# A change to a kernel

A Trainium2 kernel in raw Bass. Each change is traced through the code before it is run; then its result is given, and at the end why.

## The inputs

From the reference program:

~~~python
D_MODEL = 1024
BATCH = 1
SEQ = 1024
DEPTH = 2
DEC_BATCH = 1
DEC_SEQ = 32
PAST_LEN = 512
CHUNK = 64
Q_BLOCK = 128
D_HEAD = 64
H_A = (D_MODEL // 2) // D_HEAD
B_WIDTH = D_MODEL // 2
G_B = 4
B_CHUNK = 128
H_C = (D_MODEL // 2) // D_HEAD
KV_C = max(1, H_C // 4)
H_IDX = 4
D_IDX = 64
TOPK_MAX = 256
D_D = D_MODEL // 2
CONV_W = 3
D_FF = 4 * D_MODEL
N_EVEN = (DEPTH + 1) // 2
N_ODD = DEPTH // 2
EPS = 1e-6
NEG = -1e30
EVEN_SPLITS = (H_A * D_HEAD, H_A * D_HEAD, H_A * D_HEAD, B_WIDTH, B_WIDTH)
ODD_SPLITS = (H_C * D_HEAD, KV_C * D_HEAD, KV_C * D_HEAD, H_IDX * D_IDX, D_IDX, H_IDX, D_D, D_D, D_D)
EVEN_IN = sum(EVEN_SPLITS)
ODD_IN = sum(ODD_SPLITS)
MIX_OUT = H_A * D_HEAD + B_WIDTH
kernel_name = 'hybrid_streaming_encoder_step'
_drawn_inputs = setup_inputs
def setup_inputs(seed: int = 0) -> dict:
    key = jax.random.key(seed)
    ks = iter(jax.random.split(key, 32))
    def nrm(shape, scale=1.0):
        return jax.random.normal(next(ks), shape, jnp.float32) * scale
    def gain(shape):
        return 1.0 + 0.05 * nrm(shape)
    return {
        'x_prompt': nrm((BATCH, SEQ, D_MODEL)),
        'x_sample': nrm((DEC_BATCH, DEC_SEQ, D_MODEL)),
        'cache_a_k': nrm((N_EVEN, DEC_BATCH, PAST_LEN, H_A, D_HEAD)),
        'cache_a_v': nrm((N_EVEN, DEC_BATCH, PAST_LEN, H_A, D_HEAD)),
        'cache_c_k': nrm((N_ODD, DEC_BATCH, PAST_LEN, KV_C, D_HEAD)),
        'cache_c_v': nrm((N_ODD, DEC_BATCH, PAST_LEN, KV_C, D_HEAD)),
        'cache_c_kidx': nrm((N_ODD, DEC_BATCH, PAST_LEN, D_IDX)),
        'state_d_conv': nrm((N_ODD, DEC_BATCH, CONV_W - 1, D_D)),
        'norm_mix_g': gain((DEPTH, D_MODEL)),
        'norm_ffn_g': gain((DEPTH, D_MODEL)),
        'w_in_even': nrm((N_EVEN, D_MODEL, EVEN_IN), D_MODEL ** -0.5),
        'gq_a': gain((N_EVEN, D_HEAD)),
        'gk_a': gain((N_EVEN, D_HEAD)),
        'g_b': gain((N_EVEN, B_WIDTH)),
        'ws_b': nrm((N_EVEN, G_B, B_CHUNK, B_CHUNK), B_CHUNK ** -0.5),
        'bs_b': gain((N_EVEN, G_B, B_CHUNK)),
        'w_out_even': nrm((N_EVEN, MIX_OUT, D_MODEL), MIX_OUT ** -0.5),
        'w_in_odd': nrm((N_ODD, D_MODEL, ODD_IN), D_MODEL ** -0.5),
        'gq_c': gain((N_ODD, D_HEAD)),
        'gk_c': gain((N_ODD, D_HEAD)),
        'conv_w_d': nrm((N_ODD, CONV_W, D_D), CONV_W ** -0.5),
        'w_out_odd': nrm((N_ODD, MIX_OUT, D_MODEL), MIX_OUT ** -0.5),
        'w_ffn1': nrm((DEPTH, D_MODEL, D_FF), D_MODEL ** -0.5),
        'w_ffn2': nrm((DEPTH, D_FF, D_MODEL), D_FF ** -0.5),
    }
def setup_inputs(seed=0):
    import zlib
    import numpy as np
    out = dict(_drawn_inputs(seed))
    spreads = {}
    factors = {'gq_a': 4.208, 'gq_c': 8.0}
    for name, (base, spread) in spreads.items():
        noise = np.random.default_rng([zlib.crc32(name.encode()), seed]).standard_normal(out[name].shape)
        drawn = base * np.exp(spread * noise) if base else spread * noise
        out[name] = __import__('jax').numpy.asarray(drawn.astype(out[name].dtype))
    for name, factor in factors.items():
        out[name] = (out[name] * factor).astype(out[name].dtype)
    return out
~~~

## The kernel

This version passes the check below. Parts that the changes do not touch are left out, as marked.

~~~python
from contextlib import ExitStack
import concourse.bass as bass
from concourse import mybir
F32 = mybir.dt.float32
F32R = mybir.dt.float32r
BF16 = mybir.dt.bfloat16
I32 = mybir.dt.int32
ALU = mybir.AluOpType
ACT = mybir.ActivationFunctionType
P = 128
D = 1024
KT = D // P
TP, TS = 1024, 32
NT = TP + TS
NTT = 9
NCH, CH = 3, NT // 3
FF = 4096
PAST = 512
PT = PAST // P
HD = 64
NH = 8
# ... lines 22 to 27 stand in the diff
EQ, EK, EV, EU, EVB = 0, 4, 8, 12, 16
OQ, OK, OV, OKI, OB, OC, OH = 0, 4, 5, 8, 9, 13, 17
NZ = 21
ODD_UNITS = [(768, 256), (1024, 68), (0, 256), (256, 256), (512, 256),
             (1092, 256), (1348, 256), (1604, 256), (1860, 256), (2116, 256), (2372, 256)]
U_EIN, U_EOUT, U_F0, U_OIN, U_OOUT, U_F1 = 0, 10, 14, 46, 57, 61
J_N0 = 0
J_EIN = 1
E_UNITS = [0, 2, 4, 7, 9, 11, 13, 16, 22, 25]
E_COLS = [2048, 2304, 1536, 1792, 0, 256, 512, 768, 1024, 1280]
E_SVB, E_SQ, E_RQ, E_SK, E_RK = 6, 15, 18, 24, 27
J_EOUT = J_EIN + 31
J_F0 = J_EOUT + 8
J_N2 = J_F0 + 160
J_OI = J_N2 + 1
J_OIN = J_OI + 3
J_OS = J_OIN + 16
J_OR = J_OIN + 20
J_OOUT = J_OR + 5
J_F1 = J_OOUT + 8
NCHUNK = FF // 256
TOPK = 256
TOPK_S = (PAST + TS) // 4
SCORE0 = [0, 0, 0] + [sum(P * (b + 1) for b in range(2, n)) for n in range(3, 9)]
SC_S = sum(P * (b + 1) for b in range(2, 8))
def tok(i):
    return i * P, (P if i < 8 else TS)
def build_encoder(nc, dram):
    ctx = ExitStack()
    with ctx:
# ... lines 58 to 60 left out
        def sem(name):
            return ctx.enter_context(nc.semaphore(name))
        ZB = NT * 4
# ... lines 64 to 68 left out
        Z = at("Z", o_z, [P, NZ, NT])
        xT = at("xT", o_z, [P, KT, NT])
        hid = at("hid", o_h + 4 * ZB, [P, 2, 2, 2, NT], F32R)
        hnf = at("hnf", o_z + KT * ZB, [P, 4, NT])
        rbuf = at("rbuf", o_h + 12 * ZB, [P, 2, NT])
        hz = at("hz", o_z + KT * ZB, [P, 6, 2, NT], F32R)
        sqt = at("sqt", o_z + 20 * ZB, [P, NT])
        h = at("h", o_h, [P, KT, 2, NT], F32R)
        sq = at("sq", o_h, [P, KT, NT])
# ... lines 78 to 80 left out
        rstd = at("rstd", o_e, [P, NT])
# ... lines 82 to 86 left out
        wi = at("wi", o_f + 1824, [P, NTT, 4])
        bs_ = at("bs_", o_f + 1984, [P, 8, 8])
# ... lines 89 to 94 left out
        r_k = at("r_k", o_e + 5760, [P, NT])
# ... lines 96 to 101 left out
        pair = [at(f"pair{i}", o, [P, 2, QC]) for i, o in enumerate((o_e + 13952, o_z + 20 * ZB, o_e + 5760))]
        zs = [abuf2[:, 0, :], abuf2[:, 1, :], abuf2[:, 2, :], abuf[:, 8, :], pair[0][:, 0, :], pair[0][:, 1, :]]
        sp = [pair[1][:, 0, :], pair[1][:, 1, :], pair[2][:, 0, :], pair[2][:, 1, :]]
        tri_r, ctri_r, ident_r, dneg_r = (at(n, o_e + 11904 + 512 * i, [P, P], F32R)
                                          for i, n in enumerate(("tri_r", "ctri_r", "ident_r", "dneg_r")))
        qpa = at("qpa", o_z + EV * ZB, [P, 2, 2, NT])
# ... lines 108 to 117 left out
        score = at("score", o_e, [P, SC_S + PAST + TS])
        PS = ctx.enter_context(nc.psum_tensor("PS", [P, 8, 512], F32))
        def psz(j):
            s = 3 * (j % 2)
            return PS[:, s:s + 3, 0:CH]
        def tri3(a):
            return a.rearrange("p (c n) -> p c n", c=NCH)
        spill = nc.dram_tensor("x_spill", [P, KT * NT], F32).ap()
# ... lines 126 to 128 left out
        job_done = sem("job_done")
        set_free = [sem("set_free0"), sem("set_free1")]
# ... lines 131 to 157 left out
        class Chain:
            def __init__(self, eng, s):
                self.eng, self.s, self.n, self.loop = eng, s, 0, 0
            def link(self, ins):
                self.mark(ins)
                self.sync()
            def mark(self, ins):
                self.n += 1
                ins.then_inc(self.s, 1)
            def sync(self):
                self.eng.wait_ge(self.s, self.n + self.loop)
            def begin(self, i, per):
                self.loop, self.first, self.per = i * per, self.n, per
            def end(self, times):
                assert self.n == self.first + self.per
                self.n, self.loop = self.first + self.per * times, 0
        def evacuated(eng, j, dj2=0):
            eng.wait_ge(set_free[j % 2], j // 2 + 1 + dj2)
        def out_start(eng, dst, src, **kw):
            eng.dma_start(dst, src, **kw).then_inc(out_dma, 16)
# ... lines 178 to 186 left out
        def gemm_tile(pe, j, slot, nk, wcol, wstep, m, rhs, dj2=0, blk=None):
            if j >= 2:
                pe.wait_ge(set_free[j % 2], j // 2 + dj2)
            out = psz(j)
            for k in range(nk):
                if blk is not None:
                    tile_ready(pe, blk, k)
                for n, (a, b) in enumerate(((0, 0), (0, 1), (1, 0))):
# ... lines 195 to 198 left out
            mm.then_inc(job_done, 1)
        def ffn_h(k, b):
            return hz[:, k, b, :] if k < 6 else h[:, k - 6, b, :]
        def gemm_in_unit(pe, u, j, widths=(P, P), du=0, dj2=0, blk=None, rhs=lambda k, b: h[:, k, b, :]):
            pe.wait_ge(w_split, u + 1 + du)
            for t, m in enumerate(widths):
                gemm_tile(pe, j + t, u % 2, KT, t * P, 256, m, rhs, dj2,
                          blk if t == 0 else None)
        def pe_ffn(pe, u0, j0, blkh, c0, times):
# ... lines 208 to 214 left out
            pe.matmul(PS[:, 6, 0:TS], ones[:, :], rstd[:, TP:NT], start=True, stop=True).then_inc(ss_done, 1)
# ... lines 216 to 225 left out
            with pe.Fori(0, 7) as i:
# ... lines 227 to 230 left out
        def act_ffn(act, ch, j0, c0, times):
            for i, (b, c, n) in enumerate(((6, 0, 512), (7, 512, 512), (6, TP, TS))):
                act.wait_ge(ss_done, 3 * (times - 1) + i + 1)
                act.activation(rstd[:, c:c + n], PS[:, b, 0:n], ACT.Sqrt, bias=eps[:, 0:1],
                               scale=1.0 / D).then_inc(rt_done, 1)
            def up(c, dj2=0, dt=0):
                j = j0 if c == 0 else j0 + 2 + 10 * (c - 1)
                for t in range(2):
# ... lines 239 to 243 left out
                    act.activation(hid[:, c % 2, t, 0, :], x, ACT.Copy).then_inc(hhi_done, 1)
            up(0)
            with act.Fori(0, 7) as i:
# ... lines 247 to 249 left out
        def dve_ffn(dve, ch, j0, c0, times):
            dve.wait_ge(rt_done, 3 * times)
            ch.link(dve.reciprocal(rstd[:, :], rstd[:, :]))
            def up(c, dj2=0, dj=0, dt=0):
                j = j0 if c == 0 else j0 + 2 + 10 * (c - 1)
                for t in range(2):
                    n = c0 + 2 * c + t
                    dve.wait_ge(job_done, j + t + 1 + dj)
                    dve.scalar_tensor_tensor(tri3(rbuf[:, t, :]), psz(j + t), 0.0, tri3(rstd[:, :]), ALU.max,
                                             ALU.mult).then_inc(set_free[(j + t) % 2], 1)
                    dve.wait_ge(hhi_done, n + 1 + dt)
                    dve.tensor_tensor(hid[:, c % 2, t, 1, :], rbuf[:, t, :], hid[:, c % 2, t, 0, :].bitcast(F32),
                                      ALU.subtract).then_inc(hid_ready, 1)
            def down(c, dj2=0, dj=0):
                j = j0 + 2 + 10 * c + (2 if c < 15 else 0)
                for m in range(KT):
                    dve.wait_ge(job_done, j + m + 1 + dj)
                    dve.tensor_tensor(tri3(xT[:, m, :]), psz(j + m), tri3(xT[:, m, :]),
                                      ALU.add).then_inc(set_free[(j + m) % 2], 1)
            up(0)
            with dve.Fori(0, 7) as i:
# ... lines 271 to 284 left out
        def act_pre_ffn(act, n):
            for k in range(KT):
# ... lines 287 to 293 left out
                if k == 6:
                    act.wait_ge(job_done, {1: J_F0, 3: J_F1}[n])
                g = GAIN[n] + k
                act.activation(ffn_h(k, 0), xT[:, k, :], ACT.Copy, scale=gv[:, g:g + 1]).then_inc(hi_done, 1)
        def dve_pre_ffn(dve, n, j0):
            dve.wait_ge(x_back, 16 * (n // 2 + 1))
            for k in range(KT):
                dve.wait_ge(job_done, j0 + k + 1)
                dve.tensor_tensor(tri3(xT[:, k, :]), psz(j0 + k), tri3(xT[:, k, :]),
                                  ALU.add).then_inc(set_free[(j0 + k) % 2], 1)
                g = GAIN[n] + k
                dve.wait_ge(hi_done, 8 * NBLK[n] + k + 1)
                dve.scalar_tensor_tensor(ffn_h(k, 1), xT[:, k, :], gv[:, g:g + 1], ffn_h(k, 0).bitcast(F32),
                                         ALU.mult, ALU.subtract).then_inc(h_ready, 1)
                dve.wait_ge(sq_done, 8 * (n - 1) + k + 1)
                if k >= 1:
                    if k >= 2:
                        dve.wait_ge(ss_add, 7 * (n // 2) + k - 1)
                    dve.tensor_tensor(rstd[:, :], rstd[:, :], sqt[:, :], ALU.add).then_inc(ss_add, 1)
# ... lines 313 to 315 left out
        def act_x_sums(act):
            act.wait_ge(xss_set, 1)
            for i in range(NTT):
                m = tok(i)[1]
                act.wait_ge(x_in[i], 16)
                act.activation(xsq[0:m, i, :], xtok[0:m, i, :], ACT.Square,
                               accum_out=xss[0:m, 0, i:i + 1]).then_inc(xss_done, 1)
            act.wait_ge(xss_done, NTT)
            act.activation(xss[:, 1, :], xss[:, 0, :], ACT.Sqrt, bias=eps[:, 0:1], scale=1.0 / D).then_inc(xss_done, 1)
        def dve_x_diag(dve, ch):
            dve.wait_ge(xss_done, NTT + 1)
            ch.link(dve.reciprocal(xss[:, 0, :], xss[:, 1, :]))
            for i in range(NTT):
                dve.tensor_scalar(diag[:, i, :], ident[:, :], xss[:, 0, i:i + 1], None, ALU.mult).then_inc(xd_done, 1)
        def pe_x_spread(pe):
            pe.wait_ge(xd_done, NTT)
            d = diag[:, :, :].rearrange("p i n -> p (i n)")
            for c in range(NCH):
                mm = pe.matmul(psz(J_N0)[:, c, :], ones[:, :], d[:, c * CH:(c + 1) * CH], start=True, stop=True)
            mm.then_inc(job_done, 1)
        def act_norm(act, n):
            j = NJOB[n]
            if n == 0:
                act.wait_ge(xT_ready, NTT)
                act.dma_start(spill, xT[:, :, :].rearrange("p k n -> p (k n)")).then_inc(spilled, 16)
                act.wait_ge(job_done, j + 1)
                act.activation(tri3(rstd[:, :]), psz(j), ACT.Copy).then_inc(set_free[j % 2], 1)
            else:
# ... lines 344 to 347 left out
                act.wait_ge(job_done, j + 1)
                act.activation(tri3(rstd[:, :]), psz(j), ACT.Sqrt, bias=eps[:, 0:1],
                               scale=1.0 / D).then_inc(set_free[j % 2], 1)
            for k in range(KT):
                act.wait_ge(hf_done, 4 * n + k + 1)
                act.activation(h[:, k, 0, :], hnf[:, k % 4, :], ACT.Copy).then_inc(hi_done, 1)
        def pe_norm(pe, n):
            j = NJOB[n]
            pe.wait_ge(set_free[j % 2], j // 2)
            for k in range(KT):
                pe.wait_ge(sq_done, 8 * (n - 1) + k + 1)
                for c in range(NCH):
                    mm = pe.matmul(psz(j)[:, c, :], ones[:, :], sq[:, k, c * CH:(c + 1) * CH],
                                   start=(k == 0), stop=(k == KT - 1))
            mm.then_inc(job_done, 1)
        def dve_norm(dve, ch, n):
            evacuated(dve, NJOB[n])
            if n > 0:
                ch.link(dve.reciprocal(rstd[:, :], rstd[:, :]))
            g0 = GAIN[n]
            for k in range(KT + 1):
                if k < KT:
                    if k >= 4:
                        tile_ready(dve, NBLK[n], k - 4)
                    dve.scalar_tensor_tensor(hnf[:, k % 4, :], xT[:, k, :], gv[:, g0 + k:g0 + k + 1], rstd[:, :],
                                             ALU.mult, ALU.mult).then_inc(hf_done, 1)
                if k % 2:
                    dve.wait_ge(hi_done, 8 * NBLK[n] + k)
                    dve.tensor_tensor(h[:, k - 1, 1, :], hnf[:, (k - 1) % 4, :], h[:, k - 1, 0, :].bitcast(F32),
                                      ALU.subtract).then_inc(h_ready, 1)
        def pool_norm(pool, n):
            for k in range(1, KT, 2):
                pool.wait_ge(hi_done, 8 * NBLK[n] + k + 1)
                pool.tensor_tensor(h[:, k, 1, :], hnf[:, k % 4, :], h[:, k, 0, :].bitcast(F32),
                                   ALU.subtract).then_inc(h_odd, 1)
        def act_mix(act, b, slots, done, count, stored, bytes_):
            act.wait_ge(done, count)
# ... lines 385 to 387 left out
            for k, s in enumerate(slots):
                act.activation(h[:, k, 0, :], Z[:, s, :], ACT.Copy).then_inc(hi_done, 1)
            act.wait_ge(h_ready, HB[b] + 8)
            act.dma_start(xT[:, :, :].rearrange("p k n -> p (k n)"), spill).then_inc(x_back, 16)
        def dve_mix(dve, b, slots):
            for k, s in enumerate(slots):
                dve.wait_ge(hi_done, 8 * b + k + 1)
                dve.tensor_tensor(h[:, k, 1, :], Z[:, s, :], h[:, k, 0, :].bitcast(F32),
                                  ALU.subtract).then_inc(h_ready, 1)
# ... lines 397 to 404 left out
        def act_squares(act, s0, sq0, cnt):
            for t in range(cnt):
                act.activation(Z[:, sq0 + t, :], Z[:, s0 + t, :], ACT.Square).then_inc(zsq, 1)
        def act_root(act, r, j, cnt):
            act.wait_ge(job_done, j + 1)
            act.activation(tri3(r[0:32 * cnt, :]), psz(j)[0:32 * cnt], ACT.Sqrt,
                           bias=eps[0:32 * cnt, 0:1]).then_inc(set_free[j % 2], 1)
        def pe_sums(pe, tiles, j, q0, used=0):
            pe.wait_ge(set_free[j % 2], j // 2)
            for t, x in enumerate(tiles):
                pe.wait_ge(zsq, q0 + t + 1)
                for c in range(NCH):
                    mm = pe.matmul(psz(j)[32 * t:32 * t + 32, c, :], heads[:, :], x[:, c * CH:(c + 1) * CH],
# ... lines 418 to 420 left out
            mm.then_inc(job_done, 1)
        def dve_spread4(dve, ch, x):
            ch.link(dve.memset(x[:, :, :], 0.0))
# ... lines 424 to 429 left out
        def pe_spread4(pe, x, r, j, group):
            pe.wait_ge(sp4, group)
            pe.wait_ge(zr, group + 1)
            for t in range(4):
                pe.wait_ge(set_free[(j + t) % 2], (j + t) // 2)
                for c in range(NCH):
                    mm = pe.matmul(psz(j + t)[:, c, :], x[:, t, :], r[:, c * CH:(c + 1) * CH], start=True, stop=True)
                mm.then_inc(job_done, 1)
        def pe_spread(pe, r, j, cnt, group):
            pe.wait_ge(zr, group + 1)
            for t in range(cnt):
                pe.wait_ge(set_free[(j + t) % 2], (j + t) // 2)
# ... lines 442 to 444 left out
                mm.then_inc(job_done, 1)
# ... lines 446 to 448 left out
        def dve_scale(dve, s0, g, j, cnt):
            for t in range(cnt):
                dve.wait_ge(job_done, j + t + 1)
                dve.scalar_tensor_tensor(tri3(Z[:, s0 + t, :]), tri3(Z[:, s0 + t, :]), gv[:, g:g + 1], psz(j + t),
                                         ALU.mult, ALU.mult).then_inc(set_free[(j + t) % 2], 1)
# ... lines 454 to 475 left out
        def act_v_turns(act):
            for i in range(NTT):
                _, m = tok(i)
                act.wait_ge(v_turned, i + 1)
                act.activation(vtok[0:m, i, :], PS[0:m, 6 + i % 2, :], ACT.Copy).then_inc(v_read, 1)
# ... lines 481 to 488 left out
        def read_k_turns(eng, par):
            for n in range(par, NTT, 2):
                _, m = tok(n)
# ... lines 492 to 521 left out
        def dve_spatial(dve, ch):
            for i in range(NTT):
                _, m = tok(i)
# ... lines 525 to 534 left out
            for i in range(NTT):
# ... lines 536 to 540 left out
                dve.tensor_tensor(x, PS[:, 6 + i % 2, :].rearrange("p (g q) -> p g q", g=4)[:, :, 0:m],
                                  wsb[:, :, 0:m], ALU.add).then_inc(sg_rd, 1)
                dve.wait_ge(sg_rd, 2 * i + 1)
                u = Z[:, EU:EU + 4, c0:c0 + m]
                dve.tensor_tensor(u, x, u, ALU.mult).then_inc(sg_rd, 1)
        def pe_even_proj(pe):
# ... lines 547 to 557 left out
            pe.wait_ge(set_free[j % 2], j // 2)
            for t in range(4):
                pe.wait_ge(zsq, t + 1)
                for c in range(NCH):
                    mm = pe.matmul(psz(j)[:, c, :], ones[:, :], Z[:, EK + t, c * CH:(c + 1) * CH],
                                   start=(t == 0), stop=(t == 3))
            mm.then_inc(job_done, 1)
# ... lines 565 to 574 left out
        def act_even_proj(act):
            def tiles(n, s, func=ACT.Copy):
                for t in range(2):
                    j = J_EIN + E_UNITS[n] + t
                    act.wait_ge(job_done, j + 1)
                    act.activation(tri3(Z[:, s + t, :]), psz(j), func).then_inc(set_free[j % 2], 1)
# ... lines 581 to 587 left out
            act.wait_ge(job_done, j + 1)
            act.activation(tri3(r_q), psz(j), ACT.Sqrt, bias=eps[:, 0:1], scale=1.0 / 512).then_inc(set_free[j % 2], 1)
# ... lines 590 to 606 left out
        def dve_even_proj(dve, ch):
            evacuated(dve, J_EIN + E_SVB)
            ch.link(dve.reciprocal(r_q, r_q))
            for t in range(4):
                dve.scalar_tensor_tensor(Z[:, EVB + t, :], Z[:, EVB + t, :], gv[:, G_VB + t:G_VB + t + 1],
                                         r_q, ALU.mult, ALU.mult).then_inc(zn, 1)
# ... lines 613 to 648 left out
        def pe_stick(pe):
# ... lines 650 to 652 left out
            for it in range(NS + 4):
# ... lines 654 to 680 left out
                if 0 <= s < NS:
# ... lines 682 to 691 left out
                    h0 = (2 * p + e) * HD
                    pe.matmul(PS[64 * e:64 * e + 64, 6 + g % 2, c0:QC], vtok[:, kt, h0:h0 + HD],
                              zs[s % 6][:, c0:QC], start=first(s), stop=last(s),
                              skip_group_check=True).then_inc(a_pv, 1)
        def dve_stick(dve, ch):
            for x, y in ((tri_r, tri), (ctri_r, ctri), (ident_r, ident), (dneg_r, dneg)):
                dve.tensor_copy(x[:, :], y[:, :]).then_inc(a_c, 1)
            for it in range(NS + 4):
# ... lines 700 to 717 left out
                if 0 <= s < NS:
# ... lines 719 to 721 left out
                    dve.scalar_tensor_tensor(z, PS[:, 4 + STEPS[s][3], c0:QC], -1.0, z,
                                             ALU.mult, ALU.add).then_inc(a_t, 1)
# ... lines 724 to 729 left out
        def act_stick(act, ch):
            for it in range(NS + 4):
                if it < NS:
# ... lines 733 to 735 left out
                    ch.link(act.activation(x, x, ACT.Exp))
                    act.activation(x, x, ACT.Ln, bias=1.0).then_inc(a_l, 1)
# ... lines 738 to 744 left out
                if 0 <= s < NS:
# ... lines 746 to 749 left out
                    act.activation(spr[:, s % 4, 0, c0:QC], sp[s % 4][:, c0:QC], ACT.Copy).then_inc(a_hi, 1)
        def pool_stick(pool):
            def queries(p):
                for e in range(2):
                    pool.tensor_scalar(qpa[:, p % 2, e, 0:TP], Z[:, EQ + p, 0:TP], heads[:, e:e + 1],
                                       HD * HD ** -0.5, ALU.mult, ALU.mult).then_inc(a_q, 1)
# ... lines 756 to 761 left out
            for s in range(NS):
# ... lines 763 to 767 left out
                pool.tensor_tensor(spr[:, s % 4, 1, c0:QC], sp[s % 4][:, c0:QC],
                                   spr[:, s % 4, 0, c0:QC].bitcast(F32), ALU.subtract).then_inc(a_lo, 1)
# ... lines 770 to 786 left out
        def pe_sample_stick(pe):
# ... lines 788 to 794 left out
            for kt in range(5):
# ... lines 796 to 798 left out
                for hh in range(NH):
                    e, p = hh % 2, hh // 2
                    r = slice(64 * e, 64 * e + 64)
                    key = kpT[r, p, kt * P:(kt + 1) * P] if kt < 4 else Z[r, EK + p, TP:NT]
                    mm = pe.matmul(PS[0:n, bank + e, p * TS:(p + 1) * TS], key, Z[r, EQ + p, TP:NT],
# ... lines 804 to 814 left out
            for hh in range(NH):
                e, p = hh % 2, hh // 2
                for kt in range(5):
                    m = P if kt < 4 else TS
                    v = vpt[:, kt, hh * HD:(hh + 1) * HD] if kt < 4 else vtok[0:TS, 8, hh * HD:(hh + 1) * HD]
# ... lines 820 to 822 left out
        def dve_sample_stick(dve, ch):
# ... lines 824 to 826 left out
            for kt in range(5):
# ... lines 828 to 830 left out
                ch.link(dve.tensor_scalar(sz[0:n, kt, :].rearrange("p (e c) -> p e c", e=2),
                                          PS[0:n, b0:b0 + 2, 0:P], HD ** -0.5, None, ALU.mult))
                if kt == 4:
                    x = sz[0:TS, kt, :].rearrange("p (h q) -> p h q", h=NH)
                    ch.link(dve.tensor_tensor(x, x, dneg[0:TS, 0:TS].unsqueeze(1).to_broadcast([TS, NH, TS]), ALU.add))
                dve.scalar_tensor_tensor(sl[0:n, kt, :], sz[0:n, kt, :], -1.0, sz[0:n, kt, :], ALU.mult,
                                         ALU.min).then_inc(b_na, 1)
            dve.wait_ge(out_k, 32)
            for kt in range(5):
                n = P if kt < 4 else TS
                dve.wait_ge(b_l, kt + 1)
                dve.scalar_tensor_tensor(ssp[0:n, kt, :], sz[0:n, kt, :], 0.0, sl[0:n, kt, :],
                                         ALU.max, ALU.add).then_inc(b_sp, 1)
            for kt in range(5):
                n = P if kt < 4 else TS
                dve.wait_ge(b_s, kt + 1)
                dve.scalar_tensor_tensor(sw[0:n, kt, :], PS[0:n, kt, 0:SW], -1.0, sz[0:n, kt, :],
                                         ALU.mult, ALU.add).then_inc(b_t, 1)
            dve.wait_ge(b_pv, 1)
            dve.tensor_copy(Z[:, EQ:EQ + 4, TP:NT],
                            PS[:, 7, 0:P].rearrange("p (t q) -> p t q", t=4)).then_inc(att_a, 1)
        def act_sample_stick(act, ch):
            for kt in range(5):
# ... lines 854 to 856 left out
                ch.link(act.activation(x, x, ACT.Exp))
                act.activation(x, x, ACT.Ln, bias=1.0).then_inc(b_l, 1)
# ... lines 859 to 873 left out
        cinp = r2("cinp", 45056, [P, 4, NT + 4])
        st = r2("st", 62016, [P, 4, 72])
        yc = r2("yc", 63168, [P, NT + 2])
        ytap = at("ytap", o_z + OC * ZB, [P, NT + 2])
        zslot = lambda name, s, shape: at(name, o_z + s * ZB, shape)
        rl = [zslot("rl0", 9, [P, D]), zslot("rl1", 10, [P, D])]
        qiP = zslot("qiP", 16, [P, 4, NT])
        kiD = zslot("kiD", 11, [P, NT])
        kipT = zslot("kipT", 12, [P, PAST])
        kitok = zslot("kitok", 13, [P, NTT, HD])
        kipt = zslot("kipt", 14, [P, PT, P])
        kic = zslot("kic", 15, [P, NTT, 68])
        reach = at("reach", o_z + 6 * ZB, [P, SC_S + PAST + TS], BF16)
        qp = at("qp", o_z + 6 * ZB, [P, 2, NH, P])
        kS = Z[:, 8, :]
        kip_in, kid_in = sem("kip_in"), sem("kid_in")
        i_tp, i_rd = sem("i_tp"), sem("i_rd")
        i_mm, i_relu, i_acc = sem("i_mm"), sem("i_relu"), sem("i_acc")
        ki_out, out_c = sem("ki_out"), sem("out_c")
        sel_done = sem("sel_done")
# ... lines 894 to 900 stand in the diff
        qp_ready = sem("qp_ready")
        c_l, c_m, c_e, c_t, c_pt, c_pv = (sem(x) for x in ("c_logits", "c_max", "c_exp", "c_turned", "c_pt", "c_pv"))
        c_q, c_qt, c_at = sem("c_q"), sem("c_qt"), sem("c_at")
# ... lines 904 to 910 stand in the diff
            Zf = Z[:, :, :].rearrange("p s n -> p (s n)")
            with act.Fori(0, n // 2) as i:
                for t in range(2):
                    act.wait_ge(job_done, j0 + t + 1 + i * 2)
                    dst = Zf[:, bass.ds(i * (2 * NT) + (s0 + t) * NT, NT)]
                    act.activation(tri3(dst), psz(j0 + t), func).then_inc(set_free[(j0 + t) % 2], 1)
        def pe_odd(pe):
            gemm_in_unit(pe, U_OIN, J_OI, blk=3)
            gemm_in_unit(pe, U_OIN + 1, J_OI + 2, widths=(68,))
            pe.wait_ge(kip_in, 32)
            evacuated(pe, J_OI + 1)
            evacuated(pe, J_OI + 2)
            for i in range(PT):
                mm = pe.transpose(PS[:, 2, i * P:(i + 1) * P], kipt[:, i, :], ident[:, :])
            mm.then_inc(i_tp, 1)
            for i in range(NTT):
                c0, m = tok(i)
                mm = pe.transpose(PS[0:m, i // 7, (i % 7) * 68:(i % 7 + 1) * 68], Z[0:68, OKI, c0:c0 + m],
                                  ident[0:68, 0:68])
            mm.then_inc(i_tp, 1)
            pe.wait_ge(i_rd, 7)
            pe.wait_ge(kid_in, 16)
            for n in range(28):
                bi, hh = n // 4, n % 4
# ... lines 935 to 937 left out
                if bi < 6:
                    b = bi + 2
                    q = qiP[:, hh, b * P:(b + 1) * P]
                    for c in range(0, SCN[bi], 512):
                        w = min(512, SCN[bi] - c)
                        mm = pe.matmul(PS[:, b0 + c // 512, 0:w], q, kiD[:, c:c + w], start=True, stop=True)
                else:
                    q = qiP[:, hh, TP:NT]
                    pe.matmul(PS[0:TS, b0, :], q, kipT[:, :], start=True, stop=True)
                    mm = pe.matmul(PS[0:TS, b0 + 1, 0:TS], q, kiD[:, TP:NT], start=True, stop=True)
                mm.then_inc(i_mm, 1)
            pe.wait_ge(i_relu, 28)
            with pe.Fori(0, 4) as i:
                for s in range(2):
                    gemm_in_unit(pe, U_OIN + 2 + s, J_OIN + 2 * s, du=i * 2, dj2=i * 2)
            pe_sums(pe, [Z[:, x, :] for x in O_SQ[:4]], J_OS, 12, used=2)
            pe_sums(pe, [Z[:, O_SQ[4], :]], J_OS + 1, 16)
            gemm_in_unit(pe, U_OIN + 10, J_OIN + 18)
# ... lines 956 to 982 left out
            for it in range(72 + 3):
                t = it
                if t < 72:
# ... lines 986 to 998 left out
                    else:
                        q = qp[:, b % 2, hh, 0:TS]
                        pe.matmul(PS[0:TS, b0, :], q, kpTc[:, 0 if g == e else 1, :], start=True, stop=True)
                        mm = pe.matmul(PS[0:TS, b0 + 1, 0:TS], q, keys[:, TP:NT], start=True, stop=True)
# ... lines 1003 to 1020 left out
                if 0 <= t < 72:
# ... lines 1022 to 1026 left out
                    o = PS[0:(P if b < 8 else TS), 6, hh * HD:(hh + 1) * HD]
                    n = b + 1 if b < 8 else 5
                    for kt in range(n):
                        if b < 8:
                            w, v = pT[:, t % 2, kt * P:(kt + 1) * P], vtc[:, kt, g * HD:(g + 1) * HD]
                        elif kt < 4:
                            w, v = pT[:, t % 2, kt * TS:(kt + 1) * TS], vptc[:, kt, g * HD:(g + 1) * HD]
                        else:
                            w, v = pT[0:TS, t % 2, kt * TS:(kt + 1) * TS], vtc[0:TS, 8, g * HD:(g + 1) * HD]
# ... lines 1036 to 1040 left out
            pe.wait_ge(c_at, 9)
            pe_outproj(pe, U_OOUT, J_OOUT, 4)
        def act_odd(act, ch):
            for t in range(2):
                act.wait_ge(job_done, J_OI + t + 1)
                act.activation(tri3(qiP[:, 2 * t, :]), psz(J_OI + t), ACT.Copy, scale=heads[:, 0:1])
                act.activation(tri3(qiP[:, 2 * t + 1, :]), psz(J_OI + t), ACT.Copy,
                               scale=heads[:, 1:2]).then_inc(set_free[(J_OI + t) % 2], 1)
            act.wait_ge(job_done, J_OI + 3)
            act.activation(tri3(kiD[0:64, :]), psz(J_OI + 2)[0:64], ACT.Copy)
            act.activation(tri3(Z[0:68, OKI, :]), psz(J_OI + 2)[0:68], ACT.Copy)\
               .then_inc(set_free[(J_OI + 2) % 2], 1)
            for n in range(28):
                bi = n // 4
                act.wait_ge(i_mm, n + 1)
                if n >= 2:
                    act.wait_ge(i_acc, n - 1)
                m = ROWS[bi]
                act.activation(rl[n % 2][0:m, 0:SCN[bi]], banks(2 * (n % 4), SCN[bi], m), ACT.Relu,
# ... lines 1060 to 1081 stand in the diff
                if t >= 3:
                    act.wait_ge(sq_used, t - 2)
                act.activation(Z[:, O_SQ[t], :], Z[:, OQ + t, :], ACT.Square).then_inc(zsq, 1)
            act_root(act, Z[:, 6, :], J_OS, 4)
            act_root(act, Z[:, 7, :], J_OS + 1, 1)
            act_z_evac(act, J_OIN + 18, OB + 10, 2, ACT.Copy)
            for t in range(72):
                b, hh = t // 8, t % 8
                m, n = (P, (b + 1) * P) if b < 8 else (TS, PAST + TS)
                act.wait_ge(c_m, t + 1)
                act.activation(Lb[0:m, t % 3, 0:n], Lb[0:m, t % 3, 0:n], ACT.Exp, bias=st[0:m, 1, t:t + 1],
                               accum_out=st[0:m, 2, t:t + 1]).then_inc(c_e, 1)
                if t >= 2:
                    act_pt(act, t - 2)
            act_pt(act, 70)
            act_pt(act, 71)
            act_mix(act, 4, [0, 1, 2, 3, 9, 10, 11, 12], c_at, 9, out_c, 128)
        def act_pt(act, t):
            b = t // 8
            act.wait_ge(c_t, t + 1)
            if t >= 2:
                act.wait_ge(c_pv, t - 1)
            if b < 8:
                n = (b + 1) * P
                act.activation(pT[:, t % 2, 0:n], banks(4, n, P), ACT.Copy).then_inc(c_pt, 1)
            else:
                act.activation(pT[0:TS, t % 2, P:P + TS], PS[0:TS, 4, P:P + TS], ACT.Copy).then_inc(act_step, 1)
                act.activation(pT[:, t % 2, 0:P], PS[:, 4, 0:P], ACT.Copy).then_inc(c_pt, 1)
        def dve_odd(dve, ch):
            dve.wait_ge(i_tp, 1)
            dve.tensor_copy(kipT[:, :], PS[:, 2, :]).then_inc(i_rd, 1)
            dve.wait_ge(i_tp, 2)
            for i0, n, m, b in ((0, 7, P, 0), (7, 1, P, 1), (8, 1, TS, 1)):
# ... lines 1115 to 1121 stand in the diff
                m = ROWS[bi]
                tile = bi + 2 if bi < 6 else 8
                s = score[0:m, SC0[bi]:SC0[bi] + SCN[bi]]
                x, w = rl[n % 2][0:m, 0:SCN[bi]], wi[0:m, tile, hh:hh + 1]
                dve.wait_ge(i_relu, n + 1)
                if hh == 0:
                    dve.tensor_scalar(s, x, w, None, ALU.mult).then_inc(i_acc, 1)
                else:
                    dve.wait_ge(i_acc, n)
                    dve.scalar_tensor_tensor(s, x, w, s, ALU.mult, ALU.add).then_inc(i_acc, 1)
# ... lines 1132 to 1185 stand in the diff
                s = score[0:m, SC0[bi]:SC0[bi] + n]
                gt, eq, rank = (sel[0:m, r, 0:n] for r in range(3))
                thr = bs_[0:m, THR, bi:bi + 1]
                ch.link(dve.tensor_scalar(gt, s, thr, 0.0, ALU.is_gt, ALU.add, accum_out=bs_[0:m, GT, bi:bi + 1]))
                ch.link(dve.tensor_tensor(bs_[0:m, GT, bi:bi + 1], bs_[0:m, KV, bi:bi + 1],
                                          bs_[0:m, GT, bi:bi + 1], ALU.subtract))
                ch.link(dve.tensor_scalar(eq, s, thr, None, ALU.is_equal))
                ch.link(dve.tensor_tensor_scan(rank, eq, eq, 0.0, ALU.add, ALU.max))
                ch.link(dve.scalar_tensor_tensor(eq, rank, bs_[0:m, GT, bi:bi + 1], eq, ALU.is_le, ALU.mult))
                ch.link(dve.tensor_tensor(gt, gt, eq, ALU.add))
                ins = dve.tensor_scalar(s, gt, -1.0, BIG, ALU.add, ALU.mult)
                if bi < 6:
                    ch.link(ins)
            ins.then_inc(sel_free, 1)
            dve_recip(dve, Z[:, 6, :], J_OS, 4)
            dve_recip(dve, Z[:, 7, :], J_OS + 1, 1)
            dve_spread4(dve, ch, spread4o)
            dve.wait_ge(job_done, J_OR)
            ch.link(dve.memset(m01[:, :, :], 0.0))
            ch.link(dve.memset(m01[0:64, 0, 64:128], NEG))
            dve.memset(m01[0:64, 1, 192:256], NEG).then_inc(sel_done, 1)
            dve.wait_ge(sel_done, 1)
            dve_scale(dve, OQ, G_QC, J_OR, 4)
# ... lines 1209 to 1221 left out
            for t in range(72):
# ... lines 1223 to 1226 left out
                else:
                    mask = score[0:m, SC0[b - 2]:SC0[b - 2] + n]
# ... lines 1229 to 1231 left out
                ch.link(dve.tensor_tensor_reduce(Lb[0:m, t % 3, 0:n], banks(2 * (t % 2), n, m), mask, HD ** -0.5,
                                                 -3e38, ALU.add, ALU.max, st[0:m, 0, t:t + 1]))
                dve.tensor_scalar(st[0:m, 1, t:t + 1], st[0:m, 0, t:t + 1], -1.0, None, ALU.mult).then_inc(c_m, 1)
# ... lines 1235 to 1242 left out
        def dve_block_norm(dve, ch, b):
# ... lines 1244 to 1247 left out
            ch.link(dve.reciprocal(r, st[0:m, 2, 8 * b:8 * b + 8]))
            if b >= 1:
                dve.wait_ge(c_qt, b)
            dve.tensor_tensor(attq[0:m, :].rearrange("p (h d) -> p h d", h=8),
                              PS[0:m, 6, :].rearrange("p (h d) -> p h d", h=8),
                              r.unsqueeze(2).to_broadcast([m, 8, HD]), ALU.mult).then_inc(c_q, 1)
        def dve_block_out(dve, b):
# ... lines 1255 to 1257 left out
            dve.tensor_copy(Z[:, OQ:OQ + 4, c0:c0 + m],
                            PS[:, 7, 0:4 * m].rearrange("p (k q) -> p k q", k=4)).then_inc(c_at, 1)
        def pool_odd(pool):
            step = [0]
            def link(ins):
                step[0] += 1
                ins.then_inc(y_done, 1)
                pool.wait_ge(y_done, step[0])
            def queries(b):
# ... lines 1267 to 1269 left out
                for e in range(2):
                    pool.tensor_scalar(qp[:, b % 2, e:NH:2, 0:m], Z[:, OQ:OQ + 4, c0:c0 + m], heads[:, e:e + 1],
                                       float(HD), ALU.mult, ALU.mult).then_inc(qp_ready, 1)
# ... lines 1273 to 1279 left out
            for z0, z1, c in ((0, TP, 2), (TP, NT, TP + 4)):
                pool.tensor_tensor(cinp[:, :, c:c + z1 - z0], Z[:, OC:OC + 4, z0:z1], Z[:, OH:OH + 4, z0:z1],
                                   ALU.mult).then_inc(cv_done, 1)
            queries(2)
            pool.wait_ge(cv_done, 3)
            for k in range(4):
                x = [cinp[:, k, j:j + NT + 2] for j in range(3)]
                w = [gv[:, G_CW + 4 * j + k:G_CW + 4 * j + k + 1] for j in range(3)]
                link(pool.tensor_scalar(yc[:, :], x[0], w[0], None, ALU.mult))
                for j in (1, 2):
                    link(pool.tensor_scalar(ytap[:, :], x[j], w[j], None, ALU.mult))
                    link(pool.tensor_tensor(yc[:, :], yc[:, :], ytap[:, :], ALU.add))
                for z0, z1, y0 in ((0, TP, 0), (TP, NT, TP + 2)):
                    z = Z[:, OB + k, z0:z1]
                    link(pool.tensor_tensor(z, z, yc[:, y0:y0 + z1 - z0], ALU.mult))
# ... lines 1295 to 1297 left out
        def sp_odd(sp_, weights):
# ... lines 1299 to 1305 left out
            sp_.wait_ge(job_done, J_N2 + 1)
# ... lines 1307 to 1312 left out
            sp_.wait_ge(i_rd, 7)
# ... lines 1314 to 1320 left out
            sp_.wait_ge(job_done, J_OR)
# ... lines 1322 to 1342 left out
            for name, c in (("prompt", TP), ("sample", NT + 2)):
# ... lines 1344 to 1359 left out
        def _(sp_):
            xp = dram["x_prompt"][0].rearrange("(i p) d -> i p d", p=P)
            for i in range(NTT):
                src = xp[i] if i < 8 else dram["x_sample"][0]
                sp_.dma_start(xtok[0:tok(i)[1], i, :], src).then_inc(x_in[i], 16)
# ... lines 1365 to 1371 left out
            for dst, src in loads:
                sp_.dma_start(dst, src, allow_slow_non_contiguous=True).then_inc(vecs, 16)
            def weights(u, src, width=256, du=0):
# ... lines 1375 to 1377 left out
                dst = stage_in[s][:, :, 0:width] if src.shape[1] == KT else stage_dn[s]
                sp_.dma_start(dst, src).then_inc(w_stage[s], 16)
# ... lines 1380 to 1382 left out
            def ffn_units(u0, w1, w2):
                weights(u0, w1[:, :, 0:256])
                with sp_.Fori(0, NCHUNK - 1) as c:
                    weights(u0 + 1, w1[:, :, bass.ds(c * 256 + 256, 256)], du=c * 2)
                    weights(u0 + 2, w2[:, bass.ds(c * 2, 2), :], du=c * 2)
                weights(u0 + 31, w2[:, 30:32, :])
            for n, c in enumerate(E_COLS):
# ... lines 1390 to 1396 left out
            sp_.wait_ge(job_done, J_EIN + 27)
# ... lines 1398 to 1424 left out
        def _(pool):
# ... lines 1426 to 1432 left out
            pool.affine_select(out=tri[:, :], in_=ones[:, :], compare_op=ALU.is_ge, fill=0.0, base=0,
                               pattern=[[-1, P]], channel_multiplier=1).then_inc(consts, 1)
            pool.affine_select(out=ctri[:, :], in_=ones[:, :], compare_op=ALU.is_gt, fill=0.0, base=0,
                               pattern=[[1, P]], channel_multiplier=-1).then_inc(consts, 1)
            pool.affine_select(out=dneg[:, :], in_=dneg[:, :], compare_op=ALU.is_ge, fill=0.0, base=0,
# ... lines 1438 to 1454 left out
            def split(u, du=0, ds=0, dj=0):
                s = u % 2
                pool.wait_ge(w_stage[s], 16 * (u // 2 + 1) + ds)
                if u >= 2:
                    pool.wait_ge(job_done, last_job(u - 2) + 1 + dj)
                pool.tensor_tensor(w_sp[:, s, 0, :], stage[:, s, :], ones[:, 0:1].to_broadcast([P, UN]),
                                   ALU.mult).then_inc(w_hi_done, 1)
                pool.wait_ge(w_hi_done, u + 1 + du)
                pool.tensor_tensor(w_sp[:, s, 1, :], stage[:, s, :], w_sp[:, s, 0, :].bitcast(F32),
                                   ALU.subtract).then_inc(w_split, 1)
            def split_ffn(u0):
                for n in range(3):
                    split(u0 + n)
                with pool.Fori(0, NCHUNK - 2) as i:
                    for n in (3, 4):
                        split(u0 + n, du=i * 2, ds=i * 16, dj=i * 10)
# ... lines 1471 to 1489 left out
        def _(act):
# ... lines 1491 to 1509 left out
            for i in range(1, NTT, 2):
                act.wait_ge(y_tp, i + 1)
                act.activation(xtok[0:tok(i)[1], i, :].rearrange("p (b n) -> p b n", b=2),
                               PS[0:tok(i)[1], 2 * (i % 4):2 * (i % 4) + 2, :], ACT.Copy).then_inc(y_rd[1], 1)
        @block.vector
        def _(dve):
            ch = Chain(dve, dve_step)
            dve.memset(xss[:, :, :], 1.0).then_inc(xss_set, 1)
            ch.link(dve.memset(heads[:, :], 0.0))
            ch.link(dve.memset(spread[:, :], 0.0))
            ch.link(dve.memset(heads[0:64, 0:1], 1.0 / HD))
            ch.link(dve.memset(heads[64:128, 1:2], 1.0 / HD))
            for r in range(0, P, 32):
                ch.link(dve.memset(spread[r:r + 2, 64:128], 1.0))
                ch.link(dve.memset(spread[r:r + 1, 64:128], 0.0))
                ch.link(dve.memset(spread[r:r + 1, 0:64], 1.0))
# ... lines 1526 to 1550 left out
        def _(pe):
# ... lines 1552 to 1596 left out
def kernel(**inputs):
# ... lines 1598 to 1603 left out
    for name in _INS:
        a = _np.ascontiguousarray(inputs[name])
        arrays[f"in_{name}"] = a
        dram[name] = nc.dram_tensor(f"in_{name}", a.shape, _mybir.dt.from_np(a.dtype), kind="ExternalInput").ap()
    for name, shape in _OUTS:
        dram[name] = nc.dram_tensor(f"out_{name}", shape, _mybir.dt.float32, kind="ExternalOutput").ap()
# ... lines 1610 to 1612 left out
~~~

## The check

Each version is built for the chip and then run in the instruction-level simulator with its race detector on. The run must end, and the outputs must be finite and agree with the reference within bounds. A version can fail by a data race, a semaphore race, a deadlock, NaN or inf, wrong values, a read of memory that it has not written, or a refusal by the build. The simulator fills memory that was never written with NaN and refuses most reads of bytes that still belong to an earlier tile.

## Change 1, to the kernel above

~~~diff
--- before.py
+++ after.py
@@ -22,6 +22,7 @@
 EPS = 1e-6
 SPMAX = 20.0
 NEG = -1e30
+SC_UP = 2.0 ** 24
 BIG = 1e30
 QC = 512
 UN = 2048
@@ -894,7 +895,7 @@
         sel_free = sem("sel_free")
         spread4o = zslot("spread4o", 8, [P, 4, P])
         O_SQ = [8, 19, 20, 8, 19]
-        ge_done, ge_sum = sem("ge_done"), sem("ge_sum")
+        cand_set, act_count = sem("cand_set"), sem("act_count")
         c_tp, c_rd = sem("c_tp"), [sem("c_rd_dve"), sem("c_rd_act")]
         ks_in, cp_in, cst_in = sem("ks_in"), sem("cp_in"), sem("cst_in")
         cv_done, y_done = sem("cv_done"), sem("y_done")
@@ -904,7 +905,7 @@
         ROWS = [P] * 6 + [TS]
         SC0 = [SCORE0[b] for b in range(2, 8)] + [SC_S]
         SCN = [P * (b + 1) for b in range(2, 8)] + [PAST + TS]
-        ACT_BLOCKS, DVE_BLOCKS = (5, 4, 3, 2), (6, 1, 0)
+        ACT_BLOCKS, DVE_BLOCKS = (5, 4, 3), (2, 1, 6, 0)
         def banks(b, n, m):
             return PS[0:m, b:b + 2, :].rearrange("p b n -> p (b n)")[:, 0:n]
         def act_z_evac(act, j0, s0, n, func):
@@ -1060,22 +1061,22 @@
                                scale=HD * HD ** -0.5).then_inc(i_relu, 1)
             act.wait_ge(i_acc, 28)
             act.wait_ge(ki_out, 32)
-            def count(n, dn=0):
-                for x, bi in enumerate(ACT_BLOCKS):
-                    act.wait_ge(ge_done, 4 * n + x + 1 + dn)
-                    m = reach[:, SC0[bi]:SC0[bi] + SCN[bi]]
-                    act.activation(m, m, ACT.Copy, accum_out=bs_[:, 2, bi:bi + 1]).then_inc(ge_sum, 1)
-            Zf = Z[:, :, :].rearrange("p s n -> p (s n)")
+            def count(n):
+                act.wait_ge(cand_set, n + 1)
+                for bi in ACT_BLOCKS:
+                    r = slice(SC0[bi], SC0[bi] + SCN[bi])
+                    act.activation(reach[:, r], score[:, r], ACT.Sign, scale=-1.0, bias=bs_[:, n % 2, bi:bi + 1],
+                                   accum_out=bs_[:, 2, bi:bi + 1]).then_inc(act_count, 1)
             count(0)
             count(1)
-            for a, b, s0 in ((0, 3, OQ), (3, 6, OB - 6)):
-                with act.Fori(a, b) as i:
-                    for t, steps in enumerate(((2, 3), (4, 5, 6))):
-                        for n in steps:
-                            count(n, i * 20)
-                        act.wait_ge(job_done, J_OIN + t + 1 + i * 2)
-                        dst = Zf[:, bass.ds(i * (2 * NT) + (s0 + t) * NT, NT)]
-                        act.activation(tri3(dst), psz(J_OIN + t), ACT.Copy).then_inc(set_free[(J_OIN + t) % 2], 1)
+            n = 2
+            for t in range(12):
+                for _ in range(2 + t % 2):
+                    count(n)
+                    n += 1
+                act.wait_ge(job_done, J_OIN + t + 1)
+                act.activation(tri3(Z[:, (OQ if t < 6 else OB - 6) + t, :]), psz(J_OIN + t),
+                               ACT.Copy).then_inc(set_free[(J_OIN + t) % 2], 1)
             act_z_evac(act, J_OIN + 12, OB + 6, 4, ACT.Copy)
             act.wait_ge(sel_free, 1)
             for t in range(5):
@@ -1115,7 +1116,7 @@
                 c = (i0 - 7 * b) * 68
                 src = PS[0:m, b, c:c + n * 68].rearrange("p (i d) -> p i d", d=68)
                 dve.tensor_copy(kitok[0:m, i0:i0 + n, :], src[:, :, 0:HD]).then_inc(i_rd, 1)
-                dve.tensor_scalar(wi[0:m, i0:i0 + n, :], src[:, :, HD:68], 4 ** -0.5, None, ALU.mult).then_inc(i_rd, 1)
+                dve.tensor_scalar(wi[0:m, i0:i0 + n, :], src[:, :, HD:68], SC_UP * 4 ** -0.5, None, ALU.mult).then_inc(i_rd, 1)
             dve.wait_ge(i_rd, 7)
             for n in range(28):
                 bi, hh = n // 4, n % 4
@@ -1132,54 +1133,64 @@
                 if hh == 3 and bi < 6:
                     dve.wait_ge(i_acc, n + 1)
                     ch.link(dve.memset(score[0:64, SC0[bi] + SCN[bi] - 64:SC0[bi] + SCN[bi]], NEG))
-            THR, CAND, CNT, FLIP, BIT, KV, KEPT, NEXT = range(8)
+            CNT, KV, KEPT, THR, UP, LOW = range(2, 8)
             f = lambda r, a=0, b=7: bs_[:, r, a:b]
             u = lambda r, a=0, b=7: bs_[:, r, a:b].bitcast(I32)
             dve.wait_ge(i_acc, 28)
             ch.mark(dve.memset(f(CNT), 0.0))
-            ch.mark(dve.memset(u(KEPT), 0))
             ch.mark(dve.memset(u(THR), -1))
-            ch.mark(dve.memset(u(CAND), 0))
-            ch.mark(dve.memset(f(FLIP), -2.0))
-            ch.mark(dve.memset(bs_[:, KV, 0:6], float(TOPK)))
-            ch.mark(dve.memset(bs_[:, KV, 6:7], float(TOPK_S)))
+            for bi in range(7):
+                n, k = SCN[bi], TOPK if bi < 6 else TOPK_S
+                ch.mark(dve.memset(bs_[:, KV, bi:bi + 1], float(n - 2 * k + 1 if bi in ACT_BLOCKS else n - k)))
+            dve.memset(u(0), 0).then_inc(cand_set, 1)
             ch.sync()
-            def count(bi, **kw):
-                r = slice(SC0[bi], SC0[bi] + SCN[bi])
-                m = ROWS[bi]
-                if bi in ACT_BLOCKS:
-                    return dve.tensor_scalar(reach[:, r], score[:, r], bs_[:, CAND, bi:bi + 1], None, ALU.is_ge)
-                return dve.tensor_scalar(reach[0:m, r], score[0:m, r], bs_[0:m, CAND, bi:bi + 1], 0.0,
-                                         ALU.is_ge, ALU.add, accum_out=bs_[0:m, CNT, bi:bi + 1])
-            def bit(n, dn=0):
-                for bi in ACT_BLOCKS:
-                    count(bi).then_inc(ge_done, 1)
-                ch.mark(dve.tensor_tensor(u(THR), u(THR), u(KEPT), ALU.bitwise_xor))
-                ch.mark(dve.tensor_scalar(f(FLIP), f(FLIP), 0.5, None, ALU.mult))
-                if n == 0:
-                    ch.mark(dve.memset(u(BIT), 1 << 30))
-                else:
-                    ch.mark(dve.tensor_scalar(u(BIT), u(BIT), 1, None, ALU.logical_shift_right))
-                for bi in DVE_BLOCKS[:-1]:
-                    ch.mark(count(bi))
+            for n in range(32):
+                now, nxt = n % 2, (n + 1) % 2
+                dve.wait_ge(cand_set, n + 1)
+                for bi in DVE_BLOCKS:
+                    r, m = slice(SC0[bi], SC0[bi] + SCN[bi]), ROWS[bi]
+                    ch.mark(dve.tensor_scalar(reach[0:m, r], score[0:m, r], bs_[0:m, now, bi:bi + 1], 0.0,
+                                              ALU.is_lt, ALU.add, accum_out=bs_[0:m, CNT, bi:bi + 1]))
+                if n < 31:
+                    bit = 1 << (30 - n)
+                    ch.mark(dve.tensor_scalar(u(UP), u(now), bit, None, ALU.bitwise_xor))
+                    ch.mark(dve.tensor_scalar(u(nxt), u(THR), bit, None, ALU.bitwise_xor))
                 ch.sync()
-                ch.mark(dve.tensor_tensor(u(NEXT), u(THR), u(BIT), ALU.bitwise_xor))
-                ch.mark(count(DVE_BLOCKS[-1]))
-                ch.sync()
-                dve.wait_ge(ge_sum, 4 * n + 4 + dn)
-                ch.link(dve.tensor_tensor(f(KEPT), f(CNT), f(KV), ALU.is_ge))
-                ch.link(dve.tensor_tensor(u(KEPT), f(KEPT), f(FLIP), ALU.mult))
-                ch.link(dve.tensor_tensor(u(CAND), u(NEXT), u(KEPT), ALU.bitwise_xor))
-                if n == 0:
-                    ch.link(dve.memset(f(FLIP), float(1 << 31)))
-            bit(0)
-            bit(1)
-            with dve.Fori(0, 10) as i:
-                ch.begin(i, 30)
-                for n in range(3):
-                    bit(2 + n, i * 12)
-            ch.end(10)
-            THR = CAND
+                dve.wait_ge(act_count, 3 * n + 3)
+                ch.link(dve.tensor_tensor(u(KEPT), f(CNT), f(KV), ALU.is_le))
+                if n < 31:
+                    dve.copy_predicated(u(nxt), u(KEPT), u(UP)).then_inc(cand_set, 1)
+                ch.link(dve.copy_predicated(u(THR), u(KEPT), u(now)))
+            LO16, HI16, SIGN, CARRY, STEP = LOW, UP, CNT, 1, KEPT
+            ch.mark(dve.memset(u(THR)[32:64, 6:7], 0))
+            ch.link(dve.memset(u(THR)[64:128, 6:7], 0))
+            ch.link(dve.tensor_scalar(u(KEPT), u(THR), 0x7F800000, None, ALU.bitwise_and))
+            ch.link(dve.scalar_tensor_tensor(f(THR), f(KEPT), 0.0, f(THR), ALU.is_gt, ALU.mult))
+            ch.link(dve.tensor_scalar(f(THR), f(THR), 0.0, None, ALU.add))
+            ch.mark(dve.tensor_scalar(u(LO16), u(THR), 65535, None, ALU.bitwise_and))
+            ch.mark(dve.tensor_scalar(u(HI16), u(THR), 16, None, ALU.logical_shift_right))
+            ch.sync()
+            ch.link(dve.tensor_scalar(f(STEP), u(HI16), 32768.0, -2.0, ALU.is_ge, ALU.mult))
+            ch.link(dve.scalar_tensor_tensor(u(LO16), f(STEP), 1.0, u(LO16), ALU.add, ALU.add))
+            ch.mark(dve.tensor_scalar(f(CARRY), u(LO16), 65536.0, None, ALU.is_ge))
+            ch.mark(dve.tensor_scalar(f(SIGN), u(LO16), 0.0, None, ALU.is_lt))
+            ch.sync()
+            ch.link(dve.tensor_tensor(f(CARRY), f(CARRY), f(SIGN), ALU.subtract))
+            ch.mark(dve.tensor_tensor(u(HI16), f(CARRY), u(HI16), ALU.add))
+            ch.mark(dve.scalar_tensor_tensor(u(LO16), f(CARRY), -65536.0, u(LO16), ALU.mult, ALU.add))
+            ch.sync()
+            ch.link(dve.tensor_scalar(u(HI16), u(HI16), 16, None, ALU.logical_shift_left))
+            ch.link(dve.tensor_tensor(u(UP), u(HI16), u(LO16), ALU.bitwise_or))
+            ch.link(dve.tensor_scalar(u(KEPT), u(UP), 0x7F800000, None, ALU.bitwise_and))
+            ch.link(dve.scalar_tensor_tensor(f(UP), f(KEPT), 0.0, f(UP), ALU.is_gt, ALU.mult))
+            for bi in range(7):
+                r, m = slice(SC0[bi], SC0[bi] + SCN[bi]), ROWS[bi]
+                ch.mark(dve.memset(bs_[:, KV, bi:bi + 1], float(TOPK if bi < 6 else TOPK_S)))
+                ch.mark(dve.tensor_scalar(reach[0:m, r], score[0:m, r], bs_[0:m, UP, bi:bi + 1], 0.0,
+                                          ALU.is_ge, ALU.add, accum_out=bs_[0:m, CNT, bi:bi + 1]))
+            ch.sync()
+            ch.link(dve.tensor_tensor(u(KEPT), f(CNT), f(KV), ALU.is_ge))
+            ch.link(dve.copy_predicated(u(THR), u(KEPT), u(UP)))
             GT = CNT
             for bi in range(7):
                 m, n = ROWS[bi], SCN[bi]
~~~

### Trace

1. Hunks in order.
 - `SC_UP = 2.0 ** 24` is added.
 - Semaphores `ge_done, ge_sum` become `cand_set, act_count`.
 - `ACT_BLOCKS` becomes (5, 4, 3) and `DVE_BLOCKS` (2, 1, 6, 0).
 - The ACT count becomes a Sign pass over `score` into `reach`, with its sum in `bs_[:, 2, bi]`; both ACT loops are unrolled into 12 evacuations.
 - `wi` is scaled by `SC_UP * 4 ** -0.5`.
 - The DVE bit search is rewritten as 32 unrolled steps over `bs_` rows 0 to 7, followed by a one-ulp correction that leaves the result in `THR` (row 5).

2. Names and rows. `CNT, KV, KEPT, THR, UP, LOW = range(2, 8)` gives 2 to 7; rows 0 and 1 hold alternating candidates. `bs_` is [P, 8, 8], so row 7 and columns 0:7 fit. Blocks 5, 4, 3 plus 2, 1, 6, 0 cover all seven. The removed `Zf` in `act_odd` is not needed: the new `dst` indexes `Z` directly, and `act_z_evac` makes its own.

3. Semaphore counts. `cand_set` gets 1 from `dve.memset(u(0), 0)` and one per n = 0..30, 32 in all. ACT runs `count(0)`, `count(1)`, then six twos and six threes, so 32 counts; the last waits for `cand_set` 32. `act_count` rises by 3 per count. DVE at n = 0 waits 3, at n = 15 waits 48, at n = 31 waits 96. No cycle lies here: ACT's interleaved `job_done` waits need PE, whose projection waits for `i_relu` 28 and for evacuations, not for the search.

4. Evacuations. Trip t = 0 writes slot 0, t = 5 slot 5, t = 6 slot `OB - 6 + 6` = 9, t = 11 slot 14: the slots of the old loop, with jobs J_OIN to J_OIN+11. The following `act_z_evac(act, J_OIN + 12, ...)` takes the last four of sixteen. Consistent.

5. Can DVE overwrite a candidate row while ACT reads it? At step n DVE writes row (n+1)%2, last read by ACT in count(n-1). Step n-1 ended after `dve.wait_ge(act_count, 3 * n)`, so those reads are finished. ACT count(n+1) starts only on `cand_set` n+2, which the `copy_predicated` into that row raises, and this also orders ACT's successive `reach` writes.

6. The first count: ACT writes columns 3 to 5 of row 2, which `memset(f(CNT), 0.0)` also covers, and `cand_set` is attached to a later memset. Is the earlier write covered? The Trainium skill says the vector engine's queue is strict FIFO; its caveat about stale reads concerns a following DVE read. The later memset's completion therefore follows the earlier write. DVE's own reads are covered by `ch.sync()` and `dve.wait_ge(cand_set, n + 1)`.

7. DVE step ordering. `u(UP)` and `u(nxt)` are marked, then `ch.sync()`; `KEPT` is linked; `copy_predicated(u(nxt), ...)` is waited for by the next step's `cand_set`; THR's copy is linked before step n+1 reads it. Counts write row 2 columns 2, 1, 6, 0 while ACT writes columns 3 to 5: disjoint bytes.

8. `reach` bytes. ACT blocks lie in slots 6 and 7 (offsets up to 8448 bytes, two ZB). ACT now writes first, but only after `cand_set` from DVE, which issued every earlier score op, so the ordering matches the old `ge_done`. Later reuse of slots 6 to 8 comes after DVE has waited `act_count` 96. `score[:, r]` of blocks 3 to 5 is filled on 128 partitions, with `ROWS` = P.

9. Search by hand. THR = 0xFFFFFFFF, candidate 0. If kept, THR = 0 and the next candidate is 0x40000000; otherwise it is 0xFFFFFFFF xor bit 30 = 0xBFFFFFFF, about -2, the right negative branch. Step 30 uses bit 0 and step 31 tests it: sign plus 31 bits. DVE blocks test L <= n-k, equal to count(>=) >= k.

10. ACT test. Sign(candidate - score) sums to 2L + E - n, with E the ties. The bound n-2k+1 gives L <= n-k for E of 0 or 1. With E >= 2 it can reject a true threshold, never accept a false one. Does that break zero scores, which tie when all four relus are zero? Rejection leaves THR at the predecessor, and the tail tries the successor `UP` with a real `is_ge` count and takes it if it still has k. So the fault is repaired there.

11. Tail arithmetic. For positive THR, `STEP` = 0 and LO16 becomes LO+1; for negative, -2+1 gives LO-1. Overflow gives CARRY 1, borrow gives -1; HI16 and LO16 follow below 2^24, exact. At zero: rejection of +0 and -0 leaves a negative denormal, which the exponent mask turns to 0 and `+ 0.0` cleans. Were ACT to flush denormals, THR would end at -2^-126, whose successor is masked to zero and accepted. `SC_UP` is a power of two and only order matters, since scores become a mask.

12. NaN? Column 6 on partitions 32 to 127 has CNT 0, so it is always kept and climbs to 0x7FFFFFFF. Those are integer operations only; ACT reads columns 3 to 5 and DVE 32 rows. Before float use the memsets of `u(THR)[32:64, 6:7]` and `[64:128, 6:7]` zero them. Real rows have at least 256 unmasked scores (384 - 64 = 320), so THR stays finite.

13. Aliases: CARRY is row 1, read by ACT's last count, finished at 96. HI16 = UP, SIGN = CNT, STEP = KEPT are each rewritten after a sync. KV is reset to k before both the last test and the GT loop. The GT loop reads row 5, the new THR.

14. Legality. Immediates for bit operations are raw 32-bit patterns per the Trainium skill on DVE scalar operands. Mixed fp32/int32 inputs convert on load. Does `copy_predicated` keep all 32 bits of an int32? The Trainium skill says integer operands are converted and exact only below 2^24 in the fp32 ALU, and does not say whether a predicated copy is raw. If it were not, values would be wrong; nothing printed shows that. The Sign filler entry in every table set is likewise not stated, but the compiler places loads.

15. Weighing: semaphore counts, row alternation and tie repair all close. The riskiest new access is ACT's bias read of `bs_[:, n % 2, ...]`, closed by `dve.wait_ge(act_count, 3 * n + 3)`. The remaining doubt is the int32 `copy_predicated`, and a build rule for it. The forecast is a pass.

Verdict before the run: it passes the check (chance of passing: 76 in 100).

### Result

The version passed the check. It also gave the right result on a Trainium2 chip.

## Why change 1 passed

A near version produced NaN or inf:

~~~text
NonfiniteError: bs__68 has 96 nonfinite elements, 10.714285714285714%
~~~

From that version to this one:

~~~diff
--- before.py
+++ after.py
@@ -1163,6 +1163,9 @@
                 ch.link(dve.copy_predicated(u(THR), u(KEPT), u(now)))
             LO16, HI16, SIGN, CARRY, STEP = LOW, UP, CNT, 1, KEPT
+            ch.mark(dve.memset(u(THR)[32:64, 6:7], 0))
+            ch.link(dve.memset(u(THR)[64:128, 6:7], 0))
             ch.link(dve.tensor_scalar(u(KEPT), u(THR), 0x7F800000, None, ALU.bitwise_and))
             ch.link(dve.scalar_tensor_tensor(f(THR), f(KEPT), 0.0, f(THR), ALU.is_gt, ALU.mult))
+            ch.link(dve.tensor_scalar(f(THR), f(THR), 0.0, None, ALU.add))
             ch.mark(dve.tensor_scalar(u(LO16), u(THR), 65535, None, ALU.bitwise_and))
             ch.mark(dve.tensor_scalar(u(HI16), u(THR), 16, None, ALU.logical_shift_right))
@@ -1179,4 +1182,6 @@
             ch.link(dve.tensor_scalar(u(HI16), u(HI16), 16, None, ALU.logical_shift_left))
             ch.link(dve.tensor_tensor(u(UP), u(HI16), u(LO16), ALU.bitwise_or))
+            ch.link(dve.tensor_scalar(u(KEPT), u(UP), 0x7F800000, None, ALU.bitwise_and))
+            ch.link(dve.scalar_tensor_tensor(f(UP), f(KEPT), 0.0, f(UP), ALU.is_gt, ALU.mult))
             for bi in range(7):
                 r, m = slice(SC0[bi], SC0[bi] + SCN[bi]), ROWS[bi]
~~~

The easiest break was column 6 of `bs_`, the sample block. `ROWS` gives it `TS` = 32 rows, so no count ever writes `CNT` on partitions 32 to 127. There `CNT` stays 0 against a bound of n - k = 544 - 136 = 408, so `ALU.is_le` keeps every candidate. `THR` goes to 0, then gains all 31 bits: 0x7FFFFFFF, which read as fp32 is NaN.

The search only moves these bits as integers. The tail then reads them as floats: `scalar_tensor_tensor(f(THR), f(KEPT), 0.0, f(THR), ALU.is_gt, ALU.mult)`. `memset(u(THR)[32:64, 6:7], 0)` and `memset(u(THR)[64:128, 6:7], 0)` clear them first, and `ch.link` on the second waits for both.

The near version lacks these memsets. Its message counts 96 nonfinite elements at 10.714 %: 96 of 896, which is 96 partitions of a [128, 7] view. That is column 6, partitions 32 to 127. The message names no instruction; the float read above is likely. The other added lines treat zeros and denormals, not these bits.

The rule, that the check rejects nonfinite values that a vector engine instruction reads as floats even in unused rows, comes from the message and the code; the bit pattern comes from the code.

The trace in hindsight. The forecast was right. Step 12 decided it: it derived 0x7FFFFFFF on the unused rows and named the two memsets, and the near run's 96 elements match.

Step 6 holds where it says "completion therefore follows the earlier write". What the code shows is eight memsets (one `THR`, seven `KV`) between `memset(f(CNT), 0.0)` and the one that raises `cand_set`; ACT's wait for `cand_set` covers them all before ACT may start. The run reported no race there, and the chip result was right.

Step 14's open doubt, int32 `copy_predicated`, is settled by the result for this use: it built and gave right values.

To carry over. When a search runs over all partitions of a tile but its counts fill only some rows, work out the bit pattern the unused rows end with, and check that a line clears them before the first instruction that reads them as floats.
